# A change to a kernel

A Trainium2 kernel in Tile for eight cores. Each change is traced through the code before it is run; then its result is given, and at the end why.

## The inputs

From the reference program:

~~~python
D_MODEL = 1024
BATCH = 1
SEQ = 256
DEPTH = 1
RWKV_HEADS = 8
RWKV_HEAD_DIM = 64
RWKV_WIDTH = RWKV_HEADS * RWKV_HEAD_DIM
DECAY_LORA = 64
ICLR_LORA = 64
GATE_LORA = 128
ATTN_HEADS = 8
ATTN_HEAD_DIM = 64
ATTN_WIDTH = ATTN_HEADS * ATTN_HEAD_DIM
MOBA_BLOCK = 256
MOBA_TOP_K = 3
Q_CHUNK = 128
POOL_WINDOWS = (2, 4, 8, 16)
POOL_GROUPS = 4
POOL_GROUP_DIM = 128
POOL_WIDTH = POOL_GROUPS * POOL_GROUP_DIM
N_BRANCH = 3
D_FF = 4 * D_MODEL
RMS_EPS = 1e-6
GN_EPS = 64e-5
NEG_INF = -1e30
RWKV_IN = 3 * RWKV_WIDTH + DECAY_LORA + ICLR_LORA + GATE_LORA
ATTN_IN = 3 * ATTN_WIDTH
GATE_IN = N_BRANCH * D_MODEL
N_IN = RWKV_IN + ATTN_IN + POOL_WIDTH + GATE_IN
kernel_name = 'hybrid_rwkv7_moba_pool_gated_block'
_drawn_inputs = setup_float32
def setup_float32(seed: int = 0) -> dict:
    key = jax.random.key(0)
    ks = jax.random.split(key, 24)
    L, D, W = DEPTH, D_MODEL, RWKV_WIDTH
    nrm = lambda k, s: jax.random.normal(k, s, jnp.float32)
    return {
        'x': nrm(ks[0], (BATCH, SEQ, D)),
        'norm1_g': 1.0 + 0.05 * nrm(ks[1], (L, D)),
        'w_in': nrm(ks[2], (L, D, N_IN)) * D ** -0.5,
        'shift_mu': jax.random.uniform(ks[3], (L, RWKV_IN), jnp.float32),
        'w0': jax.random.uniform(ks[4], (L, W), jnp.float32, minval=-6.0, maxval=-1.0),
        'w_up': nrm(ks[5], (L, DECAY_LORA, W)) * 0.5 * DECAY_LORA ** -0.5,
        'a0': 0.5 * nrm(ks[6], (L, W)),
        'a_up': nrm(ks[7], (L, ICLR_LORA, W)) * 0.5 * ICLR_LORA ** -0.5,
        'g_up': nrm(ks[8], (L, GATE_LORA, W)) * GATE_LORA ** -0.5,
        'k_k': 0.85 + 0.05 * nrm(ks[9], (L, W)),
        'k_a': 1.0 + 0.05 * nrm(ks[10], (L, W)),
        'r_k': 0.1 * nrm(ks[11], (L, RWKV_HEADS, RWKV_HEAD_DIM)),
        'lnx_g': 1.0 + 0.05 * nrm(ks[12], (L, W)),
        'lnx_b': 0.01 * nrm(ks[13], (L, W)),
        'qn_g': 1.0 + 0.05 * nrm(ks[14], (L, ATTN_HEAD_DIM)),
        'kn_g': 1.0 + 0.05 * nrm(ks[15], (L, ATTN_HEAD_DIM)),
        'pool_w': nrm(ks[16], (L, POOL_GROUPS, POOL_GROUP_DIM, POOL_GROUP_DIM)) * POOL_GROUP_DIM ** -0.5,
        'pool_scale': 1.0 + 0.1 * nrm(ks[17], (L, POOL_WIDTH)),
        'w_branch': nrm(ks[18], (L, N_BRANCH, W, D)) * W ** -0.5,
        'w_out': nrm(ks[19], (L, D, D)) * D ** -0.5,
        'norm2_g': 1.0 + 0.05 * nrm(ks[20], (L, D)),
        'w_ff1': nrm(ks[21], (L, D, D_FF)) * D ** -0.5,
        'w_ff2': nrm(ks[22], (L, D_FF, D)) * D_FF ** -0.5,
    }
def setup_float32(seed=0):
    import zlib
    import numpy as np
    out = dict(_drawn_inputs(seed))
    spreads = {}
    factors = {'w_up': 8.0,
     'k_k': 17.884,
     'k_a': 3.54,
     'lnx_g': 4.091,
     'lnx_b': 30.041,
     'qn_g': 8.0,
     'kn_g': 8.0}
    for name, (base, spread) in spreads.items():
        noise = np.random.default_rng([zlib.crc32(name.encode()), seed]).standard_normal(out[name].shape)
        drawn = base * np.exp(spread * noise) if base else spread * noise
        out[name] = __import__('jax').numpy.asarray(drawn.astype(out[name].dtype))
    for name, factor in factors.items():
        out[name] = (out[name] * factor).astype(out[name].dtype)
    return out
def setup_inputs():
    return {k: jnp.asarray(v).astype(jnp.bfloat16) for k, v in setup_float32(0).items()}
~~~

## The kernel

This version passes the check below. Parts that the changes do not touch are left out, as marked.

~~~python
import math
import ml_dtypes
import numpy as np
from concourse import bass, mybir
BF = mybir.dt.bfloat16
F32 = mybir.dt.float32
ALU = mybir.AluOpType
ACT = mybir.ActivationFunctionType
AX = mybir.AxisListType
ENG = mybir.EngineType
G8 = [list(range(8))]
MESH = ("core_a", "core_b", "hbm")
T, D = 256, 1024
C_DECAY = math.exp(-0.5)
def input_shard_spec():
    return {
# ... lines 17 to 19 left out
        "w_up": (None, None, MESH), "a_up": (None, None, MESH), "g_up": (None, None, MESH),
# ... lines 21 to 24 left out
        "w_ff1": (None, None, MESH),
        "w_ff2": (None, MESH, None),
    }
def _tables():
    tab = np.zeros((8, 128, 768), np.float32)
    p = np.arange(128)[:, None]
    f = np.arange(128)[None, :]
    for c in range(8):
        slope = 2.0 ** (-8.0 * (c + 1) / 8)
        w = (2, 4, 8, 16)[c // 2]
        for b, (tb, sb) in enumerate(((0, 0), (1, 0), (1, 1))):
            t, s = tb * 128 + p, sb * 128 + f
            tab[c, :, b * 128:(b + 1) * 128] = np.where(s <= t, -slope * (t - s), -1e30)
        for b, (sb, tb) in enumerate(((0, 0), (0, 1), (1, 1))):
            s, t = sb * 128 + p, tb * 128 + f
            band = ((s <= t) & (s > t - w)) / np.minimum(t + 1, w)
            tab[c, :, 384 + b * 128:384 + (b + 1) * 128] = band - (s == t)
    return tab.astype(ml_dtypes.bfloat16)
def _masks():
    p = np.arange(128)[:, None]
    f = np.arange(128)[None, :]
    bd = (p // 32) == (f // 32)
    su, sl, iu = p < f, p > f, p <= f
    cen = np.zeros((128, 64))
# ... lines 49 to 68 stand in the diff
                assert step() is not None
            continue
        credit += gap
# ... lines 72 to 81 stand in the diff
        with tc.manual_schedule(engines={ENG.PE, ENG.Activation, ENG.DVE, ENG.SP}):
            _body(tc, nc, ins, outs, sb, pp)
def _body(tc, nc, ins, outs, sb, pp):
    out = outs[0]
    V, S, P, TE, SY = nc.vector, nc.scalar, nc.gpsimd, nc.tensor, nc.sync
    tab_d = nc.inline_tensor(_tables(), name="tab")
    msk_d = nc.inline_tensor(_masks(), name="msk")
    mm = TE.matmul
    def st(name, shape, dt=BF):
        return sb.tile(shape, dt, name=name)
# ... lines 92 to 98 stand in the diff
                                           **({"rearrange": pat} if pat.startswith("R p S") else {"repeat": pat}))
            cc.wait_inc(cc.sems[0], 16, acquire=[dst])
    prA = st("prA", [16, 128])
    prB = st("prB", [16, 128])
    prC = st("prC", [16, 128])
    warm = st("warm", [128, 1], F32)
    V.memset(warm[:], 0.0)
    V.memset(prB[:], 0.0)
    V.memset(prC[:], 0.0)
    x = ins["x"][0]
    xa = [st(f"xa{h}", [128, 1024]) for h in range(2)]
    for h in range(2):
        SY.dma_start(out=xa[h][:], in_=x[h * 128:(h + 1) * 128, :])
    msk = st("msk", [128, 832])
    ident = msk[:, 0:128]
    mu = ins["shift_mu"][0]
    S.dma_start(out=ident, in_=msk_d[:, 0:128])
    S.dma_start(out=prA[8:10, :], in_=mu[1536:1792].rearrange("(a b) -> a b", a=2))
    pid = SY.partition_id()
    win = ins["w_in"][0].rearrange("(k p) c -> p k c", p=128)
    SY.dma_start(out=prA[0:8, :], in_=ins["norm1_g"][0].rearrange("(k p) -> k p", k=8))
    w_lora = st("w_lora", [128, 8, 256])
# ... lines 121 to 144 stand in the diff
    SY.dma_start(out=w_p[:], in_=win[:, :, bass.ds((pid // 2) * 128 + 3328, 128)])
    w_g = [st(f"w_g{n}", [128, 8, 128]) for n in range(3)]
    for n in range(3):
        SY.dma_start(out=w_g[n][:], in_=win[:, :, bass.ds(pid * 128 + 3840 + n * 1024, 128)])
    wbr = ins["w_branch"][0]
    wb_ap = st("wb_ap", [128, 8, 128])
    wb_r = st("wb_r", [64, 8, 128])
    SY.dma_start(out=wb_ap[0:64], in_=wbr[1].rearrange("(r p) c -> p r c", p=64))
    SY.dma_start(out=wb_ap[64:128], in_=wbr[2].rearrange("(r p) c -> p r c", p=64))
    SY.dma_start(out=wb_r[:], in_=wbr[0].rearrange("(r p) c -> p r c", p=64))
    xs = st("xs", [128, 2, 128])
    SY.dma_start(out=xs[:], in_=x.rearrange("(h p) d -> p h d", p=128)[:, :, bass.ds(pid * 128, 128)])
    w_o = st("w_o", [128, 8, 128])
    SY.dma_start(out=w_o[:], in_=ins["w_out"][0].rearrange("(r p) c -> p r c", p=128))
    w_f1 = st("w_f1", [128, 8, 512])
    SY.dma_start(out=w_f1[:], in_=ins["w_ff1"][0].rearrange("(r p) c -> p r c", p=128))
    w_f2 = st("w_f2", [128, 4, 1024])
    SY.dma_start(out=w_f2[:], in_=ins["w_ff2"][0].rearrange("(j p) c -> p j c", p=128))
    S.activation(out=warm[:], in_=warm[:], func=ACT.Exp)
    ones = st("ones", [128, 256])
    V.memset(ones[:], 1.0)
    mhalf = st("mhalf", [128, 4], F32)
    V.memset(mhalf[:], -0.5)
    xnT = st("xnT", [128, 8, 256])
    ssq = st("ssq", [128, 4], F32)
    rstd = st("rstd", [128, 2], F32)
    junk = st("junk", [128, 512])
    junk2 = st("junk2", [128, 512])
    xn = [st(f"xn{h}", [128, 1024]) for h in range(2)]
    pfA = st("pfA", [128, 16], F32)
# ... lines 175 to 187 stand in the diff
            prow(prC, row, ins[n][0], P)
        prow(prC, 0, ins["r_k"][0, 0], P)
        prow(prC, 3, ins["pool_scale"][0], P, lo=64)
        prow(prC, 4, ins["norm2_g"][0], P, n=128)
        for i, n in enumerate(("lnx_g", "lnx_b")):
# ... lines 193 to 219 stand in the diff
        for _ in proj_steps(t_, w, lo, n):
            pass
    def shift_mix(m, p_, n, om, muc):
        S.activation(out=m[:], in_=p_[:], func=ACT.Copy, scale=om)
        V.scalar_tensor_tensor(out=m[:, 1:256], in0=p_[:, 0:255], scalar=muc, in1=m[:, 1:256], op0=ALU.mult, op1=ALU.add)
    hB = st("hB", [64, 8], F32)
    dB = st("dB", [64, 8], F32)
    hC = st("hC", [128, 8], F32)
    rkc = st("rkc", [64, 1])
    R = {}
    yap = st("yap", [128, 256])
    yapg = st("yapg", [128, 8, 256])
    gates = [st(f"gate{n}", [128, 256]) for n in range(3)]
    m12 = st("m12", [128, 256])
    id2 = st("id2", [128, 128])
    g1l = st("g1l", [128, 2, 64])
    g2l = st("g2l", [128, 2, 64])
    r_ = st("r_", [64, 256])
    k2 = st("k2", [64, 256])
    v_ = st("v_", [64, 256])
    vc = st("vc", [128, 2, 64])
# ... lines 241 to 252 stand in the diff
        V.tensor_scalar(out=dB[:, 0:2], in0=hB[:, 0:2], scalar1=0.5, scalar2=None, op0=ALU.mult)
        V.tensor_scalar(out=dB[:, 2:5], in0=hB[:, 2:5], scalar1=-1.0, scalar2=1.0, op0=ALU.mult, op1=ALU.add)
# ... lines 255 to 277 stand in the diff
        V.tensor_scalar(out=eb[:, 1:2], in0=cs[:, 127:128], scalar1=-0.5 * C_DECAY, scalar2=None, op0=ALU.mult)
        av = st("av", [64, 256])
        P.tensor_scalar(out=av[:], in0=tha[:], scalar1=0.5, scalar2=0.5, op0=ALU.mult, op1=ALU.add)
# ... lines 281 to 286 stand in the diff
        ep = st("ep", [64, 257])
        V.memset(ep[:, 0:1], 0.0)
        en = st("en", [64, 256])
        S.activation(out=ep[:, 1:257], in_=cs[:], func=ACT.Exp, scale=-0.5 * C_DECAY, bias=eb[:, 0:1])
        S.activation(out=en[:], in_=cs[:], func=ACT.Exp, scale=0.5 * C_DECAY, bias=eb[:, 1:2])
        kr2 = st("kr2", [128, 2], F32)
        V.tensor_scalar(out=kr2[:], in0=kn2[:], scalar1=1e-24, scalar2=None, op0=ALU.max)
        V.reciprocal(out=kr2[:], in_=kr2[:])
        kdg = st("kdg", [128, 2, 128])
        for b in range(2):
# ... lines 297 to 306 stand in the diff
        V.scalar_tensor_tensor(out=ar[:, 0, :], in0=k_[:], scalar=dB[:, 5:6], in1=ep[:, 0:256], op0=ALU.mult,
# ... lines 308 to 315 stand in the diff
        for c in range(2):
            t_ = ps(f"pmn{c}", [128, 2, 128])
            mm(t_[:, 0, :], lhsT=b_t[:, h2[c]], rhs=a_t[:, h2[c]], start=True, stop=True)
            mm(t_[:, 1, :], lhsT=a_t[:, h2[c]], rhs=b_t[:, h2[c]], start=True, stop=True)
            pmn.append(t_)
        for c in range(2):
            MN[c] = st(f"MN0_{c}", [128, 2, 128])
            V.tensor_tensor(out=MN[c][:], in0=pmn[c][:], in1=msk[:, 128:384].rearrange("p (b f) -> p b f", b=2),
                            op=ALU.mult)
            Y[c] = st(f"Y0_{c}", [128, 128])
            V.tensor_tensor(out=Y[c][:], in0=MN[c][:, 0, :], in1=ident, op=ALU.add)
        yield 400
        def square(j, c):
            t_ = ps(f"psq{j}_{c}", [128, 2, 128])
            m, n = MN[c][:, 0, :], MN[c][:, 1, :]
            mm(t_[:, 1, :], lhsT=m, rhs=n, start=True, stop=True)
            nw = st(f"MN{j}_{c}", [128, 2, 128])
            if j < 4:
                mm(t_[:, 0, :], lhsT=n, rhs=m, start=True, stop=True)
                S.activation(out=nw[:], in_=t_[:], func=ACT.Copy)
            else:
                S.activation(out=nw[:, 1, :], in_=t_[:, 1, :], func=ACT.Copy)
            MN[c] = nw
        def grow(j, c):
            t_ = ps(f"pY{j}_{c}", [128, 128])
            mm(t_[:], lhsT=MN[c][:, 1, :], rhs=Y[c][:], start=True, stop=True)
            nw = st(f"Y{j}_{c}", [128, 128])
            V.tensor_tensor(out=nw[:], in0=t_[:], in1=Y[c][:], op=ALU.add)
            Y[c] = nw
        square(1, 0)
        square(1, 1)
        for c in range(2):
            No[c] = st(f"No{c}", [128, 128])
            V.tensor_tensor(out=No[c][:], in0=pmn[c][:, 1, :], in1=msk[:, 384:512], op=ALU.mult)
        V.scalar_tensor_tensor(out=r_[:, 1:256], in0=p_r[:, 0:255], scalar=hB[:, 2:3], in1=r_[:, 1:256], op0=ALU.mult,
# ... lines 351 to 365 stand in the diff
            old = MN[c]
            square(3, c)
# ... lines 368 to 374 stand in the diff
        t_ = ps("pak0", [128, 2, 128])
        mm(t_[:], lhsT=k_t[:, h2[0]], rhs=ar[:, :, h2[0]], start=True, stop=True)
        V.tensor_tensor(out=akq[0][:], in0=t_[:], in1=msk[:, 512:768].rearrange("p (b f) -> p b f", b=2), op=ALU.mult)
        for c in range(2):
            old = MN[c]
            square(4, c)
# ... lines 381 to 387 stand in the diff
        S.activation(out=vc[:], in_=pvc[:], func=ACT.Copy)
        grow(4, 0)
        grow(4, 1)
        wv0 = st("wv0", [128, 64])
        pw0 = ps("pw0", [128, 64])
        mm(pw0[:], lhsT=akq[0][:, 0, :], rhs=vc[:, 0, :], start=True, stop=True)
        S.activation(out=wv0[:], in_=pw0[:], func=ACT.Copy)
# ... lines 395 to 401 stand in the diff
            mm(t_[:, 0, :], lhsT=Y[c][:], rhs=No[c][:], start=True, stop=True)
            mm(t_[:, 1, :], lhsT=No[c][:], rhs=Y[c][:], start=True, stop=True)
            g_ = st(f"GG{c}", [128, 2, 128])
            S.activation(out=g_[:], in_=t_[:], func=ACT.Copy)
            GG.append(g_)
        gmat(0)
        pt0 = ps("pt0", [128, 64])
        mm(pt0[:], lhsT=Y[0][:], rhs=wv0[:], start=True, stop=True)
        tv0 = st("tv0", [128, 64])
# ... lines 411 to 417 stand in the diff
        pt1 = ps("pt1", [128, 64])
        mm(pt1[:], lhsT=GG[0][:, 1, :], rhs=tv0[:], start=True, stop=True)
        S.activation(out=G2T[:], in_=pG2[:], func=ACT.Copy)
        tv1 = st("tv1", [128, 64])
        V.tensor_tensor(out=tv1[:], in0=pt1[:], in1=tv0[:], op=ALU.add)
        V.tensor_tensor(out=GI1[:], in0=GG[1][:, 1, :], in1=ident, op=ALU.add)
        qb = st("qb", [128, 2, 128])
        pqb = ps("pqb", [128, 2, 128])
# ... lines 426 to 432 stand in the diff
        mm(pt2[:], lhsT=G2T[:], rhs=tv1[:], start=True, stop=True)
        u0 = st("u0", [128, 64])
        V.tensor_tensor(out=u0[:], in0=pt2[:], in1=tv1[:], op=ALU.add)
        pS1 = ps("pS1", [128, 128])
        mm(pS1[:], lhsT=GG[1][:, 0, :], rhs=GG[1][:, 1, :], start=True, stop=True)
        S1 = st("S1", [128, 128])
        V.tensor_tensor(out=S1[:], in0=pS1[:], in1=GI1[:], op=ALU.add)
        off = st("off", [128, 4, 128])
        poff = ps("poff", [128, 4, 128])
        mm(poff[:, 0:2, :], lhsT=k_t[:, h2[0]], rhs=ar[:, :, h2[1]], start=True, stop=True)
        mm(poff[:, 2:4, :], lhsT=b_t[:, h2[0]], rhs=ar[:, :, h2[1]], start=True, stop=True)
        S.activation(out=off[:], in_=poff[:], func=ACT.Copy)
        mm(po[0][:], lhsT=qb[:, 0, :], rhs=u0[:], start=False, stop=True)
        ov = st("ov", [128, 2], F32)
        yr = [st(f"yr{h}", [64, 128]) for h in range(2)]
        R["yrg"] = [st(f"yrg{h}", [64, 8, 128]) for h in range(2)]
        def norm_a(c):
            osq = st(f"osq{c}", [128, 64])
            S.activation(out=osq[:], in_=po[c][:], func=ACT.Square, scale=0.125, accum_out=ov[:, c:c + 1])
            V.tensor_scalar(out=ov[:, c:c + 1], in0=ov[:, c:c + 1], scalar1=64e-5, scalar2=None, op0=ALU.add)
            P.tensor_tensor(out=ov[:, c:c + 1], in0=ov[:, c:c + 1], in1=mhalf[:, 0:1], op=ALU.pow)
        def norm_b(c):
            y1 = st(f"y1_{c}", [128, 64])
            V.scalar_tensor_tensor(out=y1[:], in0=po[c][:], scalar=ov[:, c:c + 1], in1=g1l[:, c, :], op0=ALU.mult,
                                   op1=ALU.mult)
            pyr = ps(f"pyr{c}", [64, 128])
            mm(pyr[:], lhsT=g2l[:, c, :], rhs=ident, start=True, stop=False)
            mm(pyr[:], lhsT=y1[:], rhs=ident, start=False, stop=True)
# ... lines 461 to 467 stand in the diff
        mm(pw1[:], lhsT=akq[1][:, 0, :], rhs=vc[:, 1, :], start=True, stop=False)
        mm(pw1[:], lhsT=off[:, 0, :], rhs=vc[:, 0, :], start=False, stop=False)
        mm(pw1[:], lhsT=off[:, 2, :], rhs=u0[:], start=False, stop=True)
        Z1 = st("Z1", [128, 128])
        S.activation(out=Z1[:], in_=pZ[:], func=ACT.Copy)
        wv1 = st("wv1", [128, 64])
        V.tensor_copy(out=wv1[:], in_=pw1[:])
        po[1] = ps("po1", [128, 64])
# ... lines 476 to 482 stand in the diff
        V.tensor_copy(out=tv3[:], in_=pt3[:])
        yield "g2l"
        norm_b(0)
        pt4 = ps("pt4", [128, 64])
# ... lines 487 to 501 stand in the diff
        S.activation(out=xg[:], in_=xg[:], func=ACT.Tanh, scale=0.5)
        yield 50
        V.tensor_scalar(out=xg[:], in0=xg[:], scalar1=0.5, scalar2=0.5, op0=ALU.mult, op1=ALU.add)
        ppC = fs("ppC", [128, 5], BF)
        TE.transpose(out=ppC[:], in_=prC[0:5, :], identity=ident[0:5, 0:5])
        V.tensor_copy(out=hC[:, 0:5], in_=ppC[:])
        V.tensor_copy(out=rkc[:], in_=ppC[0:64, 0:1])
        V.tensor_scalar(out=hC[:, 5:6], in0=hC[:, 4:5], scalar1=0.5, scalar2=None, op0=ALU.mult)
        V.tensor_scalar(out=id2[:], in0=ident, scalar1=2.0, scalar2=None, op0=ALU.mult)
        yield 100
        pg = fs("pg", [128, 2, 64])
        for b in range(2):
            mm(pg[:, b, :], lhsT=xg[:, h2[b]], rhs=g_up[:], start=True, stop=True)
        yield 100
# ... lines 516 to 534 stand in the diff
        V.tensor_tensor(out=g2l[:], in0=g2l[:], in1=gt_[:], op=ALU.mult)
        R["g2l"] = True
    def attention():
        ptok = fs("ptok", [128, 2, 192])
# ... lines 539 to 546 stand in the diff
        qj = st("qj", [128, 64])
        for h in range(2):
            for i in range(2):
                S.activation(out=qj[:], in_=ptok[:, h, i * 64:(i + 1) * 64], func=ACT.Square, scale=0.125,
                             accum_out=qss[:, h, i:i + 1])
            yield 50
        qsf = qss[:].rearrange("p a b -> p (a b)")
        V.tensor_scalar(out=qsf, in0=qsf, scalar1=1e-6, scalar2=None, op0=ALU.add)
        P.tensor_tensor(out=qsf, in0=qsf, in1=mhalf[:], op=ALU.pow)
        yield 300
        yield 300
        pqt = fs("pqt", [64, 2, 256], BF)
        for h in range(2):
            for i in range(2):
                V.tensor_scalar(out=tok[:, h, i * 64:(i + 1) * 64], in0=tok[:, h, i * 64:(i + 1) * 64],
                                scalar1=qss[:, h, i:i + 1], scalar2=None, op0=ALU.mult)
        yield 50
        for h in range(2):
            for i in range(2):
                TE.transpose(out=pqt[:, i, h2[h]], in_=tok[:, h, i * 64:(i + 1) * 64], identity=ident)
        yield 200
        qk_n = st("qk_n", [64, 2, 256])
        for i in range(2):
            S.activation(out=qk_n[:, i, :], in_=pqt[:, i, :], func=ACT.Copy, scale=hC[0:64, 1 + i:2 + i])
# ... lines 571 to 573 left out
        pl, lg, mx, pe, sm, ptp = ({} for _ in range(6))
        for h in range(2):
            n = 128 * (h + 1)
            pl[h] = fs(f"pl{h}", [128, n])
            mm(pl[h][:], lhsT=qk_n[:, 0, h2[h]], rhs=qk_n[:, 1, 0:n], start=True, stop=True)
# ... lines 579 to 584 left out
            yield 100
        for h in range(2):
            n = 128 * (h + 1)
            pe[h] = st(f"pe{h}", [128, n])
            sm[h] = st(f"sm{h}", [128, 1], F32)
            S.activation(out=pe[h][:], in_=lg[h][:], func=ACT.Exp, bias=mx[h][:], accum_out=sm[h][:])
            yield 100
        for h in range(2):
            V.reciprocal(out=sm[h][:], in_=sm[h][:])
            V.tensor_scalar(out=pe[h][:], in0=pe[h][:], scalar1=sm[h][:], scalar2=None, op0=ALU.mult)
            yield 100
        for h in range(2):
            n = 128 * (h + 1)
            ptp = fs(f"ptp{h}", [128, n], BF)
            for b in range(h + 1):
                TE.transpose(out=ptp[:, b * 128:(b + 1) * 128], in_=pe[h][:, b * 128:(b + 1) * 128], identity=ident)
            yield 100
            S.activation(out=pT[:, h * 128:h * 128 + n], in_=ptp[:], func=ACT.Copy)
            yield 50
        pya = fs("pya", [64, 256])
        mm(pya[:, 0:128], lhsT=va[:, 0, :], rhs=pT[:, 0:128], start=True, stop=True)
        mm(pya[:, 128:256], lhsT=va[:, 0, :], rhs=pT[:, 128:256], start=True, stop=False)
        mm(pya[:, 128:256], lhsT=va[:, 1, :], rhs=pT[:, 256:384], start=False, stop=True)
        yield 200
# ... lines 609 to 614 stand in the diff
                mm(pu[:, h, :], lhsT=xnT[:, k, h2[h]], rhs=w_p[:, k, :], start=(k == 0), stop=(k == 7))
                if k % 4 == 3:
                    yield 220
        us = st("us", [128, 2, 128])
        S.activation(out=us[:], in_=pu[:], func=ACT.Copy)
        yield 100
        pd = fs("pd", [128, 256])
        mm(pd[:, 0:128], lhsT=us[:, 0, :], rhs=tab[:, 384:512], start=True, stop=True)
        mm(pd[:, 128:256], lhsT=us[:, 0, :], rhs=tab[:, 512:640], start=True, stop=False)
        mm(pd[:, 128:256], lhsT=us[:, 1, :], rhs=tab[:, 640:768], start=False, stop=True)
        yield 160
        dT = st("dT", [128, 256])
        V.tensor_copy(out=dT[:], in_=pd[:])
        yield 100
        pyp = fs("pyp", [128, 256])
        mm(pyp[64:128, :], lhsT=pool_w[:], rhs=dT[:], start=True, stop=True)
        yield 100
# ... lines 632 to 646 stand in the diff
        for i, lo in ((0, 0), (1, 64)):
            pb_ = fs(f"pb{i}", [128, 256])
            for r in range(8):
                mm(pb_[:], lhsT=wb_ap[lo:lo + 64, r, :], rhs=yapg[lo:lo + 64, r, :], start=(r == 0), stop=(r == 7))
                if r % 2:
                    yield 214
            m_ = st(f"mb{i}", [128, 256])
# ... lines 654 to 660 stand in the diff
        for r in range(8):
            mm(pbr[:], lhsT=wb_r[:, r, :], rhs=R["yrg"][h][:, r, :], start=(r == 0), stop=(r == 7))
        m0 = st(f"m0_{h}", [128, 128])
        V.scalar_tensor_tensor(out=m0[:], in0=gates[0][:, h2[h]], scalar=1.0, in1=pbr[:], op0=ALU.add, op1=ALU.mult)
        mg = st(f"mg{h}", [128, 128])
        V.tensor_tensor(out=mg[:], in0=m0[:], in1=m12[:, h2[h]], op=ALU.add)
        mgg[h] = st(f"mgg{h}", [128, 8, 128])
        bcast("mg", mgg[h][:], mg[:], 8, f"e2{h}")
        px[h] = ps(f"px{h}", [128, 128])
        mm(px[h][:], lhsT=xs[:, h, :], rhs=id2[:], start=True, stop=False)
    def wout(h):
        for r in range(8):
            mm(px[h][:], lhsT=w_o[:, r, :], rhs=mgg[h][:, r, :], start=False, stop=(r == 7))
        x1g = st(f"x1g{h}", [128, 128])
        V.tensor_scalar(out=x1g[:], in0=px[h][:], scalar1=hC[:, 5:6], scalar2=None, op0=ALU.mult)
        x1gg[h] = st(f"x1gg{h}", [128, 8, 128])
        bcast("x1", x1gg[h][:], x1g[:], 8, f"e3{h}")
    def x1tok(h):
        px2 = fs(f"px2_{h}", [128, 128])
        for r in range(8):
            mm(px2[:], lhsT=mgg[h][:, r, :], rhs=w_o[:, r, :], start=(r == 0), stop=(r == 7))
        x1t[h] = st(f"x1t{h}", [128, 128], F32)
        V.scalar_tensor_tensor(out=x1t[h][:], in0=px2[:], scalar=0.5, in1=xs[:, h, :], op0=ALU.mult, op1=ALU.add)
        jk = st(f"jk{h}", [128, 128])
        sq2[h] = st(f"sq2{h}", [128, 1], F32)
        S.activation(out=jk[:], in_=x1t[h][:], func=ACT.Square, scale=1.0 / 32, accum_out=sq2[h][:])
# ... lines 687 to 690 left out
        V.tensor_reduce(out=s2[h][:], in_=sq2g[:].rearrange("p r o -> p o r"), axis=AX.X, op=ALU.add)
        V.tensor_scalar(out=s2[h][:], in0=s2[h][:], scalar1=1e-6, scalar2=None, op0=ALU.add)
        V.reciprocal(out=s2[h][:], in_=s2[h][:])
    def ffn(h):
        act = []
        pf2 = [ps(f"pf2_{h}_{q}", [128, 4, 128]) for q in range(2)]
# ... lines 697 to 699 left out
        for j in range(4):
            pz = fs(f"pz{h}_{j}", [128, 128])
            for r in range(8):
                mm(pz[:], lhsT=w_f1[:, r, j * 128:(j + 1) * 128], rhs=x1gg[h][:, r, :], start=(r == 0), stop=(r == 7))
            rl = st(f"rl{h}_{j}", [128, 128])
            S.activation(out=rl[:], in_=pz[:], func=ACT.Relu)
            aj = st(f"aj{h}_{j}", [128, 128])
            V.tensor_tensor(out=aj[:], in0=rl[:], in1=rl[:], op=ALU.mult)
            act.append(aj)
            if j >= 2:
                down(j - 2)
        down(2)
        down(3)
        fp = st(f"fp{h}", [128, 8, 128])
        V.tensor_copy(out=fp[:, 4:8, :], in_=pf2[1][:])
        S.activation(out=fp[:, 0:4, :], in_=pf2[0][:], func=ACT.Copy)
        fg[h] = st(f"fg{h}", [128, 8, 128])
        bcast("ff", fg[h][:], fp[:], 8, f"e5{h}", "R p S f -> S p R f")
    def final(h):
        pfin = ps(f"pfin{h}", [128, 128])
        for r in range(8):
            mm(pfin[:], lhsT=ident, rhs=fg[h][:, r, :], start=(r == 0), stop=(r == 7))
        of = st(f"of{h}", [128, 128])
        V.scalar_tensor_tensor(out=of[:], in0=pfin[:], scalar=s2[h][:], in1=x1t[h][:], op0=ALU.mult, op1=ALU.add)
        ofg = st(f"ofg{h}", [128, 8, 128])
# ... lines 725 to 738 stand in the diff
~~~

## The check

Each version is built for the chip and then run in the instruction-level simulator with its race detector on. The run must end, and the outputs must be finite and agree with the reference within bounds. A version can fail by a data race, a semaphore race, a deadlock, NaN or inf, wrong values, a read of memory that it has not written, or a refusal by the build. The simulator fills memory that was never written with NaN and refuses most reads of bytes that still belong to an earlier tile. Tile gives a tile its slot at its first write; tiles of one tag take their slots in the order in which the code first writes them, while other ready work may be reordered; a deadlock over slots is found when the kernel is built.

## Change 1, to the kernel above

~~~diff
--- before.py
+++ after.py
@@ -49,20 +49,26 @@
     cen[:64] = np.eye(64) - 1.0 / 64
     parts = [np.eye(128), 1.0 * (su & bd), 1.0 * (sl & bd), 1.0 * (sl & ~bd), 1.0 * su, 1.0 * iu, cen]
     return np.concatenate(parts, axis=1).astype(ml_dtypes.bfloat16)
-def _interleave(main, fillers, done):
+def _interleave(main, fillers, done, idle):
     fillers = list(fillers)
-    credit, turn = 0, 0
+    turn = 0
     def step():
         nonlocal turn
-        while fillers:
+        tried = 0
+        while fillers and tried < len(fillers):
             turn %= len(fillers)
             try:
                 cost = next(fillers[turn])
-                turn += 1
-                return cost
             except StopIteration:
                 fillers.pop(turn)
+                tried = 0
+                continue
+            turn += 1
+            if cost is not None:
+                return cost
+            tried += 1
         return None
+    credit = 0
     for gap in main:
         if isinstance(gap, str):
             while gap not in done:
@@ -72,10 +78,13 @@
         while credit > 0:
             cost = step()
             if cost is None:
+                idle(credit)
+                credit = 0
                 break
             credit -= cost
     while step() is not None:
         pass
+    assert not fillers
 def kernel(tc, ins, outs):
     nc = tc.nc
     with tc.sbuf_pool(name="sb", bufs=1) as sb, tc.psum_pool(name="ps", bufs=8) as pp:
@@ -92,7 +101,16 @@
     def ps(name, shape, dt=F32):
         return pp.tile(shape, dt, name=name, tag="m", bufs=5)
     def fs(name, shape, dt=F32):
-        return pp.tile(shape, dt, name=name, tag="f", bufs=3)
+        return pp.tile(shape, dt, name=name, tag="f", bufs=2)
+    zz = st("zz", [128, 256])
+    V.memset(zz[:], 0.0)
+    wps = pp.tile([128, 256], F32, name="wps", tag="w", bufs=1)
+    def idle(ns):
+        n = int(ns * 2.4) // 128
+        while n > 0:
+            w = 256 if n > 1 else 128
+            mm(wps[:, 0:w], lhsT=zz[:, 0:128], rhs=zz[:, 0:w], start=True, stop=True)
+            n -= w // 128
     def bcast(name, dst, src, n, stream, pat="R p f -> S p R f"):
         with tc.collective(replica_groups=G8, shared_outs=[dst], sems=1, stream=stream) as cc:
             cc.remote_dma_broadcast_einops(dst, src, remote_sem=cc.sems[0],
@@ -121,24 +139,24 @@
     SY.dma_start(out=w_lora[:], in_=win[:, :, 1536:1792])
     def prow(t_, row, ap, eng=SY, lo=0, n=64):
         eng.dma_start(out=t_[row:row + 1, lo:lo + n], in_=ap.unsqueeze(0))
+    w_r, w_k, w_v = (st(f"w_{n}", [128, 8, 64]) for n in "rkv")
+    SY.dma_start(out=w_k[:], in_=win[:, :, bass.ds(pid * 64 + 512, 64)])
     prow(prB, 0, ins["w0"][0])
     prow(prB, 1, ins["a0"][0])
     w_up = st("w_up", [128, 64])
     SY.dma_start(out=w_up[0:64, :], in_=ins["w_up"][0])
     SY.dma_start(out=w_up[64:128, :], in_=ins["a_up"][0])
     SY.dma_start(out=prB[2:5, 0:64], in_=mu[0:1536].rearrange("(i c) -> i c", i=3)[:, bass.ds(pid * 64, 64)])
-    w_r, w_k, w_v = (st(f"w_{n}", [128, 8, 64]) for n in "rkv")
-    SY.dma_start(out=w_k[:], in_=win[:, :, bass.ds(pid * 64 + 512, 64)])
     prow(prB, 5, ins["k_k"][0])
     prow(prB, 6, ins["k_a"][0])
     SY.dma_start(out=w_r[:], in_=win[:, :, bass.ds(pid * 64, 64)])
     SY.dma_start(out=w_v[:], in_=win[:, :, bass.ds(pid * 64 + 1024, 64)])
+    w_at = st("w_at", [128, 8, 192])
+    for i, o in enumerate((1792, 2304, 2816)):
+        SY.dma_start(out=w_at[:, :, i * 64:(i + 1) * 64], in_=win[:, :, bass.ds(pid * 64 + o, 64)])
     SY.dma_start(out=msk[:, 128:832], in_=msk_d[:, 128:832])
     g_up = st("g_up", [128, 64])
     SY.dma_start(out=g_up[:], in_=ins["g_up"][0])
-    w_at = st("w_at", [128, 8, 192])
-    for i, o in enumerate((1792, 2304, 2816)):
-        SY.dma_start(out=w_at[:, :, i * 64:(i + 1) * 64], in_=win[:, :, bass.ds(pid * 64 + o, 64)])
     tab = st("tab", [128, 768])
     SY.dma_start(out=tab[:], in_=tab_d[bass.ds(pid, 1)].rearrange("o p f -> (o p) f"))
     w_p = st("w_p", [128, 8, 128])
@@ -175,13 +193,38 @@
     omA = st("omA", [128, 2], F32)
     g1b = st("g1b", [128, 8])
     pows = []
-    for h in range(2):
+    idle(20 * 107)
+    def sumsq(h):
         S.activation(out=junk[:], in_=xa[h][:, 0:512], func=ACT.Square, scale=1.0 / 32, accum_out=ssq[:, 2 * h:2 * h + 1])
         V.scalar_tensor_tensor(out=junk2[:], in0=xa[h][:, 512:1024], scalar=1.0 / D, in1=xa[h][:, 512:1024],
                                op0=ALU.mult, op1=ALU.mult, accum_out=ssq[:, 2 * h + 1:2 * h + 2])
+    def rs(h):
         V.scalar_tensor_tensor(out=rstd[:, h:h + 1], in0=ssq[:, 2 * h:2 * h + 1], scalar=1e-6,
                                in1=ssq[:, 2 * h + 1:2 * h + 2], op0=ALU.add, op1=ALU.add)
         pows.append(P.tensor_tensor(out=rstd[:, h:h + 1], in0=rstd[:, h:h + 1], in1=mhalf[:, 0:1], op=ALU.pow))
+    def scale_x(h):
+        for q in range(2):
+            V.tensor_scalar(out=xn[h][:, q * 512:(q + 1) * 512], in0=xa[h][:, q * 512:(q + 1) * 512],
+                            scalar1=rstd[:, h:h + 1], scalar2=None, op0=ALU.mult)
+    def flip_x(h):
+        hs = slice(h * 128, (h + 1) * 128)
+        tp = [ps(f"tp{h}_{q}", [128, 4, 128], BF) for q in range(2)]
+        for k in range(8):
+            TE.transpose(out=tp[k // 4][:, k % 4, :], in_=xn[h][:, k * 128:(k + 1) * 128], identity=ident)
+        for k in (5, 6, 7):
+            S.activation(out=xnT[:, k, hs], in_=tp[1][:, k - 4, :], func=ACT.Copy, scale=pfA[:, k:k + 1])
+        V.tensor_tensor(out=xnT[:, 0:4, hs], in0=tp[0][:], in1=g1b[:, 0:4].unsqueeze(2).to_broadcast([128, 4, 128]),
+                        op=ALU.mult)
+        V.tensor_scalar(out=xnT[:, 4, hs], in0=tp[1][:, 0, :], scalar1=pfA[:, 4:5], scalar2=None, op0=ALU.mult)
+    sumsq(0)
+    rs(0)
+    sumsq(1)
+    ppA = ps("ppA", [128, 10], BF)
+    TE.transpose(out=ppA[:], in_=prA[0:10, :], identity=ident[0:10, 0:10])
+    S.activation(out=pfA[:, 0:10], in_=ppA[:], func=ACT.Copy)
+    V.tensor_copy(out=g1b[:], in_=ppA[:, 0:8])
+    scale_x(0)
+    rs(1)
     with tc.issue_after(pows[1].ins):
         lnx = st("lnx", [128, 2, 64])
         for row, n in ((1, "qn_g"), (2, "kn_g")):
@@ -193,27 +236,13 @@
             P.dma_start(out=lnx[:, i, :], in_=ins[n][:, :].to_broadcast([128, 64]))
         pool_w = st("pool_w", [128, 64])
         P.dma_start(out=pool_w[:], in_=ins["pool_w"][0, 0])
-    ppA = ps("ppA", [128, 10], BF)
-    TE.transpose(out=ppA[:], in_=prA[0:10, :], identity=ident[0:10, 0:10])
-    S.activation(out=pfA[:, 0:10], in_=ppA[:], func=ACT.Copy)
-    V.tensor_copy(out=g1b[:], in_=ppA[:, 0:8])
-    for h in range(2):
-        tp = ps(f"tp{h}", [128, 8, 128], BF)
-        for q in range(2):
-            V.tensor_scalar(out=xn[h][:, q * 512:(q + 1) * 512], in0=xa[h][:, q * 512:(q + 1) * 512],
-                            scalar1=rstd[:, h:h + 1], scalar2=None, op0=ALU.mult)
-            for k in range(4 * q, 4 * q + 4):
-                TE.transpose(out=tp[:, k, :], in_=xn[h][:, k * 128:(k + 1) * 128], identity=ident)
-        hs = slice(h * 128, (h + 1) * 128)
-        V.tensor_tensor(out=xnT[:, 0:4, hs], in0=tp[:, 0:4, :], in1=g1b[:, 0:4].unsqueeze(2).to_broadcast([128, 4, 128]),
-                        op=ALU.mult)
-        for k in (4, 5, 6):
-            S.activation(out=xnT[:, k, hs], in_=tp[:, k, :], func=ACT.Copy, scale=pfA[:, k:k + 1])
-        V.tensor_scalar(out=xnT[:, 7, hs], in0=tp[:, 7, :], scalar1=pfA[:, 7:8], scalar2=None, op0=ALU.mult)
+    flip_x(0)
+    scale_x(1)
+    flip_x(1)
     V.tensor_scalar(out=omA[:], in0=pfA[:, 8:10], scalar1=-1.0, scalar2=1.0, op0=ALU.mult, op1=ALU.add)
     def proj_steps(t_, w, lo, n, step=8):
         for k in range(8):
-            mm(t_[:], lhsT=w[:, k, lo:lo + n], rhs=xnT[:, k, :], start=(k == 0), stop=(k == 7))
+            mm(t_, lhsT=w[:, k, lo:lo + n], rhs=xnT[:, k, :], start=(k == 0), stop=(k == 7))
             if k % step == step - 1:
                 yield 107 * step
     def proj(t_, w, lo, n):
@@ -241,12 +270,12 @@
     h2 = (slice(0, 128), slice(128, 256))
     def rwkv():
         p_wa = ps("p_wa", [128, 256])
-        proj(p_wa, w_lora, 0, 128)
-        ppB = fs("ppB", [128, 7], BF)
+        proj(p_wa[:], w_lora, 0, 128)
+        ppB = ps("ppB", [128, 7], BF)
         xwa = st("xwa", [128, 256])
         shift_mix(xwa, p_wa, 128, omA[:, 0:1], pfA[:, 8:9])
         p_k = ps("p_k", [64, 256])
-        proj(p_k, w_k, 0, 64)
+        proj(p_k[:], w_k, 0, 64)
         TE.transpose(out=ppB[:], in_=prB[0:7, :], identity=ident[0:7, 0:7])
         S.activation(out=xwa[0:64, :], in_=xwa[0:64, :], func=ACT.Tanh)
         V.tensor_copy(out=hB[:, 0:7], in_=ppB[0:64, :])
@@ -255,23 +284,24 @@
         V.tensor_scalar(out=dB[:, 5:6], in0=hB[:, 5:6], scalar1=-1.0, scalar2=None, op0=ALU.mult)
         V.tensor_scalar(out=dB[:, 6:7], in0=hB[:, 6:7], scalar1=0.5, scalar2=None, op0=ALU.mult)
         V.tensor_scalar(out=dB[:, 7:8], in0=hB[:, 6:7], scalar1=-0.5, scalar2=1.0, op0=ALU.mult, op1=ALU.add)
-        za = ps("za", [64, 256])
-        mm(za[:], lhsT=w_up[64:128, :], rhs=xwa[64:128, :], start=True, stop=True)
-        zw = ps("zw", [64, 256])
-        mm(zw[:], lhsT=w_up[0:64, :], rhs=xwa[0:64, :], start=True, stop=True)
+        pz_ = ps("zz_", [64, 2, 256])
+        zw, za = pz_[:, 0, :], pz_[:, 1, :]
+        mm(za, lhsT=w_up[64:128, :], rhs=xwa[64:128, :], start=True, stop=True)
+        mm(zw, lhsT=w_up[0:64, :], rhs=xwa[0:64, :], start=True, stop=True)
         k_ = st("k_", [64, 256])
         S.activation(out=k_[:], in_=p_k[:], func=ACT.Copy, scale=dB[:, 3:4])
         V.scalar_tensor_tensor(out=k_[:, 1:256], in0=p_k[:, 0:255], scalar=hB[:, 3:4], in1=k_[:, 1:256],
                                op0=ALU.mult, op1=ALU.add)
         thw = st("thw", [64, 256], F32)
-        S.activation(out=thw[:], in_=zw[:], func=ACT.Tanh, scale=0.5, bias=dB[:, 0:1])
+        S.activation(out=thw[:], in_=zw, func=ACT.Tanh, scale=0.5, bias=dB[:, 0:1])
         tha = st("tha", [64, 256])
-        S.activation(out=tha[:], in_=za[:], func=ACT.Tanh, scale=0.5, bias=dB[:, 1:2])
+        S.activation(out=tha[:], in_=za, func=ACT.Tanh, scale=0.5, bias=dB[:, 1:2])
         ksq = st("ksq", [64, 256])
         S.activation(out=ksq[:], in_=k_[:], func=ACT.Square, scale=hB[:, 5:6])
         cs = st("cs", [64, 256], F32)
         V.tensor_tensor_scan(out=cs[:], data0=thw[:], data1=ones[0:64, :], initial=0.0, op0=ALU.add, op1=ALU.add)
-        p_r = ps("p_r", [64, 256])
+        prv = ps("prv", [64, 2, 256])
+        p_r, p_v = prv[:, 0, :], prv[:, 1, :]
         proj(p_r, w_r, 0, 64)
         eb = st("eb", [64, 2], F32)
         V.tensor_scalar(out=eb[:, 0:1], in0=cs[:, 127:128], scalar1=0.5 * C_DECAY, scalar2=None, op0=ALU.mult)
@@ -281,6 +311,7 @@
         kf = st("kf", [64, 256])
         P.tensor_scalar(out=kf[:], in0=tha[:], scalar1=dB[:, 6:7], scalar2=dB[:, 7:8], op0=ALU.mult, op1=ALU.add)
         P.tensor_tensor(out=k2[:], in0=k_[:], in1=kf[:], op=ALU.mult)
+        yield 300
         kn2 = ps("kn2", [128, 2])
         for b in range(2):
             mm(kn2[:, b:b + 1], lhsT=ksq[:, h2[b]], rhs=ones[0:64, 0:1], start=True, stop=True)
@@ -297,10 +328,10 @@
             V.tensor_scalar(out=kdg[:, b, :], in0=ident, scalar1=kr2[:, b:b + 1], scalar2=None, op0=ALU.mult)
         ka = st("ka", [64, 256])
         V.scalar_tensor_tensor(out=ka[:], in0=k_[:], scalar=hB[:, 5:6], in1=av[:], op0=ALU.mult, op1=ALU.mult)
+        yield 400
         pkr = ps("pkr", [64, 256])
         for b in range(2):
             mm(pkr[:, h2[b]], lhsT=ones[:, 0:64], rhs=kdg[:, b, :], start=True, stop=True)
-        p_v = ps("p_v", [64, 256])
         proj(p_v, w_v, 0, 64)
         ar = st("ar", [64, 2, 256])
         bk = st("bk", [64, 2, 256])
@@ -308,8 +339,8 @@
                                op1=ALU.mult)
         V.tensor_tensor(out=ka[:], in0=pkr[:], in1=ka[:], op=ALU.mult)
         V.tensor_tensor(out=bk[:, 0, :], in0=ka[:], in1=en[:], op=ALU.mult)
-        S.activation(out=r_[:], in_=p_r[:], func=ACT.Copy, scale=dB[:, 2:3])
-        yield 400
+        S.activation(out=r_[:], in_=p_r, func=ACT.Copy, scale=dB[:, 2:3])
+        yield 900
         a_t, r_t, b_t, k_t = ar[:, 0, :], ar[:, 1, :], bk[:, 0, :], bk[:, 1, :]
         MN, No, Y = [None, None], [None, None], [None, None]
         pmn = []
@@ -351,15 +382,15 @@
                                op1=ALU.add)
         V.tensor_tensor(out=k_t, in0=k2[:], in1=en[:], op=ALU.mult)
         V.tensor_tensor(out=r_t, in0=r_[:], in1=ep[:, 1:257], op=ALU.mult)
-        yield 300
+        yield 400
         for c in range(2):
             grow_old = MN[c]
             square(2, c)
             new, MN[c] = MN[c], grow_old
             grow(1, c)
             MN[c] = new
-            yield 200
-        S.activation(out=v_[:], in_=p_v[:], func=ACT.Copy, scale=dB[:, 4:5])
+            yield 400
+        S.activation(out=v_[:], in_=p_v, func=ACT.Copy, scale=dB[:, 4:5])
         V.scalar_tensor_tensor(out=v_[:, 1:256], in0=p_v[:, 0:255], scalar=hB[:, 4:5], in1=v_[:, 1:256], op0=ALU.mult,
                                op1=ALU.add)
         for c in range(2):
@@ -368,7 +399,7 @@
             new, MN[c] = MN[c], old
             grow(2, c)
             MN[c] = new
-            yield 200
+            yield 400
         R["kr"] = True
         akq = [st(f"akq{c}", [128, 2, 128]) for c in range(2)]
         pak = []
@@ -381,7 +412,7 @@
             new, MN[c] = MN[c], old
             grow(3, c)
             MN[c] = new
-            yield 150
+            yield 400
         pvc = ps("pvc", [128, 2, 64])
         for b in range(2):
             mm(pvc[:, b, :], lhsT=v_[:, h2[b]], rhs=msk[0:64, 768:832], start=True, stop=True)
@@ -395,7 +426,7 @@
         t_ = ps("pak1", [128, 2, 128])
         mm(t_[:], lhsT=k_t[:, h2[1]], rhs=ar[:, :, h2[1]], start=True, stop=True)
         V.tensor_tensor(out=akq[1][:], in0=t_[:], in1=msk[:, 512:768].rearrange("p (b f) -> p b f", b=2), op=ALU.mult)
-        yield 200
+        yield 400
         GG = []
         def gmat(c):
             t_ = ps(f"pG{c}", [128, 2, 128])
@@ -411,7 +442,7 @@
         V.tensor_copy(out=tv0[:], in_=pt0[:])
         gmat(1)
         GI1 = st("GI1", [128, 128])
-        yield 250
+        yield 400
         pG2 = ps("pG2_0", [128, 128])
         mm(pG2[:], lhsT=GG[0][:, 0, :], rhs=GG[0][:, 1, :], start=True, stop=True)
         G2T = st("G2T", [128, 128])
@@ -426,7 +457,7 @@
         for c in range(2):
             mm(pqb[:, c, :], lhsT=b_t[:, h2[c]], rhs=r_t[:, h2[c]], start=True, stop=True)
         V.tensor_tensor(out=qb[:], in0=pqb[:], in1=msk[:, 640:768].unsqueeze(1).to_broadcast([128, 2, 128]), op=ALU.mult)
-        yield 100
+        yield 400
         po = [ps("po0", [128, 64]), None]
         mm(po[0][:], lhsT=akq[0][:, 1, :], rhs=vc[:, 0, :], start=True, stop=False)
         pt2 = ps("pt2", [128, 64])
@@ -461,7 +492,7 @@
             V.tensor_copy(out=yr[c][:], in_=pyr[:])
             bcast("yr", R["yrg"][c][:], yr[c][:], 8, f"e1{c}")
         norm_a(0)
-        yield 100
+        yield 400
         pZ = ps("pZ", [128, 128])
         mm(pZ[:], lhsT=GG[1][:, 0, :], rhs=S1[:], start=True, stop=True)
         pw1 = ps("pw1", [128, 64])
@@ -476,7 +507,7 @@
         mm(po[1][:], lhsT=off[:, 1, :], rhs=vc[:, 0, :], start=True, stop=False)
         mm(po[1][:], lhsT=akq[1][:, 1, :], rhs=vc[:, 1, :], start=False, stop=False)
         mm(po[1][:], lhsT=off[:, 3, :], rhs=u0[:], start=False, stop=False)
-        yield 100
+        yield 400
         pt3 = ps("pt3", [128, 64])
         mm(pt3[:], lhsT=Y[1][:], rhs=wv1[:], start=True, stop=True)
         tv3 = st("tv3", [128, 64])
@@ -487,15 +518,15 @@
         mm(pt4[:], lhsT=Z1[:], rhs=tv3[:], start=True, stop=True)
         u1 = st("u1", [128, 64])
         V.tensor_tensor(out=u1[:], in0=pt4[:], in1=tv3[:], op=ALU.add)
-        yield 200
+        yield 400
         mm(po[1][:], lhsT=qb[:, 1, :], rhs=u1[:], start=False, stop=True)
         norm_a(1)
         yield 600
         norm_b(1)
-        yield 300
+        yield 400
     def gate_bonus():
         p_xg = fs("p_xg", [128, 256])
-        yield from proj_steps(p_xg, w_lora, 128, 128, 2)
+        yield from proj_steps(p_xg[:], w_lora, 128, 128, 2)
         xg = st("xg", [128, 256])
         shift_mix(xg, p_xg, 128, omA[:, 1:2], pfA[:, 9:10])
         yield 50
@@ -516,19 +547,24 @@
         gt_ = st("gt_", [128, 2, 64])
         S.activation(out=gt_[:], in_=pg[:], func=ACT.Copy)
         P.tensor_tensor(out=g1l[:], in0=gt_[:], in1=lnx[:, 0, :].unsqueeze(1).to_broadcast([128, 2, 64]), op=ALU.mult)
+        R["gt"] = gt_
+    def bonus():
+        gt_ = R["gt"]
         while "kr" not in R:
-            yield 100
+            yield None
         rk = st("rk", [64, 256])
         P.tensor_tensor(out=rk[:], in0=r_[:], in1=k2[:], op=ALU.mult)
         yield 100
         pbo = fs("pbo", [128, 2])
+        for b in range(2):
+            mm(pbo[:, b:b + 1], lhsT=rk[:, h2[b]], rhs=rkc[:], start=True, stop=True)
+        bo = st("bo", [128, 2], F32)
+        V.tensor_copy(out=bo[:], in_=pbo[:])
+        yield 50
         pvt = fs("pvt", [128, 2, 64], BF)
         for b in range(2):
             TE.transpose(out=pvt[:, b, :], in_=v_[:, h2[b]], identity=ident[0:64, 0:64])
-            mm(pbo[:, b:b + 1], lhsT=rk[:, h2[b]], rhs=rkc[:], start=True, stop=True)
-        yield 150
-        bo = st("bo", [128, 2], F32)
-        V.tensor_copy(out=bo[:], in_=pbo[:])
+        yield 100
         for b in range(2):
             V.scalar_tensor_tensor(out=g2l[:, b, :], in0=pvt[:, b, :], scalar=bo[:, b:b + 1], in1=lnx[:, 1, :],
                                    op0=ALU.mult, op1=ALU.add)
@@ -539,8 +575,8 @@
         for h in range(2):
             for k in range(8):
                 mm(ptok[:, h, :], lhsT=xnT[:, k, h2[h]], rhs=w_at[:, k, :], start=(k == 0), stop=(k == 7))
-                if k % 2:
-                    yield 170
+                if k % 4 == 3:
+                    yield 340
         tok = st("tok", [128, 2, 192])
         V.tensor_copy(out=tok[:], in_=ptok[:])
         qss = st("qss", [128, 2, 2], F32)
@@ -609,6 +645,7 @@
         S.activation(out=yap[0:64, :], in_=pya[:], func=ACT.Copy)
         R["attn"] = True
     def pool_gates():
+        yield from gate_bonus()
         pu = fs("pu", [128, 2, 128])
         for h in range(2):
             for k in range(8):
@@ -632,15 +669,13 @@
         V.tensor_scalar(out=yap[64:128, :], in0=pyp[64:128, :], scalar1=hC[64:128, 3:4], scalar2=None, op0=ALU.mult)
         for n in (1, 2, 0):
             pgt = fs(f"pgt{n}", [128, 256])
-            yield from proj_steps(pgt, w_g[n], 0, 128, 2)
+            yield from proj_steps(pgt[:], w_g[n], 0, 128, 2)
             S.activation(out=gates[n][:], in_=pgt[:], func=ACT.Tanh, scale=0.5)
+            if n == 1:
+                yield from bonus()
         while "attn" not in R:
-            yield 100
+            yield None
         bcast("yap", yapg[:], yap[:], 8, "e0")
-        R["e0"] = True
-    def branches():
-        while "e0" not in R:
-            yield 100
         for _ in range(8):
             yield 200
         ms = []
@@ -654,7 +689,7 @@
             V.scalar_tensor_tensor(out=m_[:], in0=gates[1 + i][:], scalar=1.0, in1=pb_[:], op0=ALU.add, op1=ALU.mult)
             ms.append(m_)
         V.tensor_tensor(out=m12[:], in0=ms[0][:], in1=ms[1][:], op=ALU.add)
-    _interleave(rwkv(), [gate_bonus(), attention(), pool_gates(), branches()], R)
+    _interleave(rwkv(), [attention(), pool_gates()], R, idle)
     px, mgg, x1gg, x1t, s2, fg, sq2 = {}, {}, {}, {}, {}, {}, {}
     def branch(h):
         pbr = ps(f"pbr{h}", [128, 128])
@@ -725,14 +760,18 @@
         bcast("of", ofg[:], of[:], 8, f"e6{h}")
         SY.dma_start(out=out[0, h * 128:(h + 1) * 128, :], in_=ofg[:].rearrange("p r d -> p (r d)"))
     branch(0)
+    idle(800)
     branch(1)
+    idle(800)
     wout(0)
     x1tok(0)
     wout(1)
     x1tok(1)
     norm2(0)
+    idle(500)
     ffn(0)
     norm2(1)
     ffn(1)
+    idle(300)
     final(0)
     final(1)
~~~

### Trace

1. The hunks in order.
 - `_interleave` gains `idle`, and `step` now skips a filler that yields None. A final `assert not fillers` is added.
 - Tag "f" goes from 3 to 2 slots. `zz`, `wps` (tag "w", 1 slot) and `idle` are new.
 - The loads of `w_k` and `w_at` move earlier.
 - The norm prologue is split into `sumsq`, `rs`, `scale_x` and `flip_x`. `tp` becomes two tiles of 1024 B each, and `ppA` comes before the scaling.
 - `proj_steps` takes an access pattern.
 - `ppB` moves from tag "f" to tag "m".
 - `za` and `zw` become halves of one tile `pz_`. `p_r` and `p_v` become halves of `prv`.
 - Yield values change. `gate_bonus` is split, with `bonus` as the second part. Both, and the former `branches`, are chained inside `pool_gates`.
 - `idle` calls are added in the tail.

2. PSUM space. "m" 5 + "f" 2 + "w" 1 = 8 banks, and 8 banks exist. `pz_` and `prv` are [64, 2, 256] F32 = 2048 B, exactly one bank each. `wps` is 1024 B.

3. Do the two fillers ever hold three "f" tiles?
 - `attention` opens `ptok`, closed by the copy and the Squares. Then come `pqt`, each `pl`, each `ptp` and `pya`, one after another. The lines that consume `pl` are left out.
 - `pool_gates` opens `p_xg`, `ppC`, `pg`, `pu`, `pd`, `pyp`, `pgt1`, then `pbo`, `pvt`, `pgt2`, `pgt0`, `pb0`, `pb1`. `pbo` is now copied to `bo` before `pvt` is written, and `pgt1` is read by its Tanh before `bonus` starts.
 - That is one tile per filler, so two at most. The main line uses "f" only after the interleave (`px2_`, `pz`), one at a time. Two slots suffice.

4. Do the "m" tiles exceed five?
 - The prologue first writes `ppA`, `tp0_0`, `tp0_1`, `tp1_0` and `tp1_1`, which is five. All have readers emitted before `p_wa` needs a slot.
 - In rwkv the worst point is `square(1, 1)`: `prv` (held for `p_v`), `pmn0`, `pmn1`, `psq1_0`, `psq1_1` = 5. `pmn` is closed by `No` right afterwards, before `psq2_0`.
 - `pkr` was closed by `ka` earlier in Vector order. No cycle.

5. Does `step` terminate?
 - With two fillers, a None raises `tried`, and at 2 the function returns None. A StopIteration resets `tried` and pops the filler.
 - At `yield "g2l"`, `R["kr"]` is already set, so `bonus` does not yield None. `pool_gates` waits on "attn" only after `g2l` is set.
 - When the main line is done, "kr" is set, `attention` always returns a cost, and it sets "attn". Both fillers end and the assert holds.

6. Is `hC` written before `attention` reads it?
 - The read, `scale=hC[0:64, 1 + i:2 + i]`, is in attention's 11th resume: 4 projection yields, 2 of 50, 2 of 300, 50 and 200 precede it.
 - The write in `gate_bonus` is in its 7th resume: 4 projection yields, 50 and 50 precede it. Turns alternate from the start, so pool's 7th comes before attention's 11th.
 - `bonus` gets `gt_` through `R["gt"]`, set at the end of `gate_bonus`. `r_`, `k2` and `v_` are complete before "kr".

7. Prologue data.
 - `flip_x` reads `pfA` and `g1b`, written just after the `ppA` transpose.
 - k 0..3 goes to the first Vector op, 4 to `tp[1][:, 0, :]`, and 5, 6, 7 to `tp[1][:, 1..3, :]`. All eight columns of `xnT` are covered.
 - `pows[1]` exists before `issue_after`, because `rs(1)` comes first.

8. `idle`. The first call has n = int(2140*2.4)//128 = 40, giving 20 matmuls of width 256. An odd n ends with width 128 and n = 0. `zz` is memset beforehand, `start=True` overwrites, and nobody reads `wps`. Its bank is its own.

9. `prv`. `proj(p_r)` finishes its group with k = 7 before `proj(p_v)` starts. The second `first_mm` clears bits over the whole bank, but per the Trainium skill's PSUM page it does not clear data, so `p_r` survives. Every matmul here has K = 128, one row position. Reads of `p_r` by Scalar and Vector come after the `p_v` writes in code, and Tile orders two engines on one bank of a tensor.

10. `pz_`. The lines are:
 `mm(za, lhsT=w_up[64:128, :], rhs=xwa[64:128, :], start=True, stop=True)`
 `mm(zw, lhsT=w_up[0:64, :], rhs=xwa[0:64, :], start=True, stop=True)`
 Both have K = 64. The first has its operands at partition 64, so its row tile is rows 64-127. The second starts at 0, so rows 0-63. Both outputs are partitions 0-63, `za` at bytes 1024-2047 and `zw` at bytes 0-1023 of one bank.
 Does anything order the two? They are adjacent on the tensor engine, with no wait of another engine between them. The second depends on `xwa[0:64]` after its Tanh, the first only on `xwa[64:128]`. That may delay the second if the Tanh is late, but it does not wait on the first's completion.
 Is queue order enough? The Trainium skill's PSUM page says different row tiles may not access one PSUM bank at the same time, that software must synchronise them, and that two such writes into one bank × quadrant raise `PSUM_COLLISION`. Its TensorE page shows matmuls in different row groups starting about 4 ns apart. At 256 columns each they overlap widely.
 Tile gives two TensorE instructions queue order only, which is not enough across row tiles. The old code gave `za` and `zw` their own tiles, hence their own banks. This suspicion stays open as a fault.

11. Other row-tile neighbours. `pb0` (rows 0-63) and `pb1` (rows 64-127) are separate tiles. `pbo`, `kn2`, `poff` and `pbr` use K = 64 at row 0 only. `pyp` has K = 128 with its output at 64. No second case appears.

12. DMA moves. `w_k` and `w_at` are allocated before their loads and read by later projections. `pid` is read before both. Tail idles touch only `wps`.

13. Weighing. Slots, generator order, indices and written data all hold on the printed lines. The one fault is `za` and `zw` in a shared bank from two row tiles, with nothing between them. The forecast is a PSUM bank conflict reported as a race. The doubt is whether the late Tanh separates the two in time and whether the detector judges by order or by time. Values would otherwise be right, since the columns are disjoint and each group is a single matmul.

Verdict before the run: it fails with a data race (chance of passing: 27 in 100).

### Result

The version failed with a data race.

~~~text
concourse.bass_interp.WorkerRaceCondition: Worker process crashed during simulation: 1 (exit code 1), 2 (exit code 1), 3 (exit code 1), 5 (exit code 1), 6 (exit code 1), 7 (exit code 1), 8 (exit code 1)
Worker 1 raised bass_rust.PsumBankConflict: PSUM bank conflict (core 0): PE WRITE(zz__307) and the earlier PE WRITE(zz__307) both use PSUM bank 4, partitions 0-31, and nothing orders them: the earlier instruction is PE instruction #110 and engine PE is only synchronized with PE instructions through #90. PSUM collision: two Tensor Engine matmuls from different row tiles (stationary operands at SBUF partitions 64 and 0, tiling mode 64x64) write the same PSUM bank quadrant (partitions 0-63 and 0-63) without ordering. The PE array runs different row tiles of one tiling mode concurrently; on trn2 t [cut]
Prior Instruction I-308 :  PE Matmult wait:S[DVE_88]>=21 out=[dt.float32@zz__307_set+256:[[512, 64], [1, 256]]] in=[dt.bfloat16@xwa_287_set+16384:[[256, 64], [1, 256]], dt.bfloat16@w_up_130_set+4096:[[64, 64], [1, 64]]] start_tensor_calc=True stop_tensor_calc=True tile_size=(64, 64) tile_position=(64, 0) ldweights=False  update:S[PE_88]++1 layer=timed_kernel
Current Instruction I-309 :  PE Matmult wait:S[Activation_88]>=12 out=[dt.float32@zz__307_set:[[512, 64], [1, 256]]] in=[dt.bfloat16@xwa_287_set:[[256, 64], [1, 256]], dt.bfloat16@w_up_130_set:[[64, 64], [1, 64]]] start_tensor_calc=True stop_tensor_calc=True tile_size=(64, 64) tile_position=(0, 0) ldweights=False  update:S[PE_88]++1 layer=timed_kernel
Prior Instruction Traceback:
File "kernel.py", line 92, in kernel
_body(tc, nc, ins, outs, sb, pp)
File "kernel.py", line 692, in _body
_interleave(rwkv(), [attention(), pool_gates()], R, idle)
File "kernel.py", line 72, in _interleave
for gap in main:
~~~

## Trying a fix

Step 10 found this fault: the two writes of `zz__307` in bank 4 are I-308 (`za`, `tile_position=(64, 0)`) and I-309 (`zw`, `(0, 0)`), with PE synchronized only through #90, short of #110. A repair must supply one bank per row tile. The message is cut.

~~~diff
--- before.py
+++ after.py
@@ -285,6 +285,7 @@
         V.tensor_scalar(out=dB[:, 6:7], in0=hB[:, 6:7], scalar1=0.5, scalar2=None, op0=ALU.mult)
         V.tensor_scalar(out=dB[:, 7:8], in0=hB[:, 6:7], scalar1=-0.5, scalar2=1.0, op0=ALU.mult, op1=ALU.add)
-        pz_ = ps("zz_", [64, 2, 256])
-        zw, za = pz_[:, 0, :], pz_[:, 1, :]
+        pza = ps("za", [64, 256])
+        pzw = ps("zw", [64, 256])
+        zw, za = pzw[:], pza[:]
         mm(za, lhsT=w_up[64:128, :], rhs=xwa[64:128, :], start=True, stop=True)
         mm(zw, lhsT=w_up[0:64, :], rhs=xwa[0:64, :], start=True, stop=True)
~~~

Two live tiles never share a bank, so the row tiles no longer meet. Tag "m" keeps five slots: `p_k`, `za` and `zw` are live here, and `p_wa` and `ppB` already have all their readers before. `prv` comes after the last readers of those three in code, so its count and the later peak of five stay as they were. PSUM stays at eight banks. The remaining risk is a second fault beyond this point, which the run never reached. Chance of passing: 86 in 100.

The patched version passed the check.

The run confirms that the race is gone and that the "m" slots suffice; the patched version was not run on a chip. The patch cures the fault. The rest of change 1 stays, tested only together. "A repair must supply one bank per row tile" is false: an ordering through completion between the two writes would also do. Separate banks need no such ordering and give up only the merged tile. No other printed place needs mending.

## Why change 1 failed

The rule stands in the message and on the Trainium skill's PSUM page: different row tiles may not write one bank and quadrant at once, and software must order them. Before the change two tiles, hence two banks, protected the lines.

A chip is exposed too. That page measured error 1004 at four or more fp32 columns; these have 256. The Tanh may separate them in some runs, but nothing guarantees it (not run).

The trace in hindsight. The forecast was right, and by the real cause; step 10 decided it. The recounts hold: 5 + 2 + 1 banks, 20 idle matmuls, five "m" tiles at `square(1, 1)`, and `hC` written in the 7th resume against a read in the 11th. Step 10's "no wait of another engine between them" is too strong: I-309 itself carries `wait:S[Activation_88]>=12`, the wait for the Tanh, but that wait does not cover the completion of I-308. Step 3 rested partly on the left-out lines that consume `pl`. Step 13's doubt is settled: the detector goes by order, and the Tanh wait does not count as one. The slot, generator and step 9 `prv` conclusions stand in the patched version too, which passed the check.

To carry over. When separate PSUM tiles are merged into one bank, compare the start partitions of the operands of every matmul that writes it: two different row tiles of one tiling mode that write the same quadrant of it need an ordering through completion, and disjoint columns or queue order do not supply it.
